# A change to a kernel

A Trainium2 kernel in raw Bass. Each change is traced through the code before it is run; then its result is given, and at the end why.

## The inputs

From the reference program:

~~~python
D_MODEL = 1024
BATCH = 1
SEQ = 512
DEPTH = 1
SSD_EXPAND = 2
D_INNER = SSD_EXPAND * D_MODEL
SSD_HEAD_DIM = 64
SSD_HEADS = D_INNER // SSD_HEAD_DIM
SSD_GROUPS = 8
SSD_STATE = 128
SSD_CONV = 5
SSD_CHUNK = 128
CONV_DIM = D_INNER + 2 * SSD_GROUPS * SSD_STATE
ATTN_HEAD_DIM = 64
ATTN_Q_HEADS = D_MODEL // ATTN_HEAD_DIM
ATTN_KV_HEADS = 4
ATTN_WIDTH = ATTN_Q_HEADS * ATTN_HEAD_DIM
KV_WIDTH = ATTN_KV_HEADS * ATTN_HEAD_DIM
WINDOW = 128
BLOCK = 128
N_BUCKETS = 32
MAX_DISTANCE = 128
D_FF = 4 * D_MODEL
EPS = 1e-6
IN_SPLITS = (D_INNER, CONV_DIM, 2 * SSD_HEADS, ATTN_WIDTH, KV_WIDTH, KV_WIDTH, 2 * D_MODEL)
N_IN = sum(IN_SPLITS)
DEPTH_2 = 2
N_A_LAYERS = DEPTH_2 // 2
N_B_LAYERS = DEPTH_2 - N_A_LAYERS
CHUNK = 128
A_WIDTH = 2 * D_MODEL
A_GROUPS = 8
A_GROUP_CH = A_WIDTH // A_GROUPS
HEAD_DIM = 64
N_Q_HEADS = D_MODEL // HEAD_DIM
N_KV_HEADS = 4
Q_PER_KV = N_Q_HEADS // N_KV_HEADS
B_WIDTH = N_Q_HEADS * HEAD_DIM
KV_WIDTH_2 = N_KV_HEADS * HEAD_DIM
def setup_inputs(seed=0):
    out = dict(first_inputs(seed))
    for name, value in second_inputs(seed + 1).items():
        if name != "x":
            out[name + "_2"] = value
    return out
def setup_inputs(seed=0):
    import zlib
    import numpy as np
    out = dict(_drawn_inputs(seed))
    spreads = {}
    factors = {'attn_sink': 8.0, 'a_ln_g_2': 3.626, 'a_ln_b_2': 8.0}
    for name, (base, spread) in spreads.items():
        noise = np.random.default_rng([zlib.crc32(name.encode()), seed]).standard_normal(out[name].shape)
        drawn = base * np.exp(spread * noise) if base else spread * noise
        out[name] = __import__('jax').numpy.asarray(drawn.astype(out[name].dtype))
    for name, factor in factors.items():
        out[name] = (out[name] * factor).astype(out[name].dtype)
    return out
~~~

## The kernel

This version passes the check below. Parts that the changes do not touch are left out, as marked.

~~~python
from contextlib import ExitStack
import math
import numpy as np
import concourse.bass as bass
from concourse import mybir
F32 = mybir.dt.float32
FR = mybir.dt.float32r
ALU = mybir.AluOpType
ACT = mybir.ActivationFunctionType
AX = mybir.AxisListType
P = 128
TOK = 512
NT = TOK // P
DM = 1024
KT = DM // P
NCOL = 512
# ... lines 17 to 25 left out
P_X0, P_Z, P_KV, P_SSD, P_QG, P_GA, P_AO, P_WO = 0, 2, 12, 13, 17, 21, 23, 25
P_MLP, P_V, P_UZ, P_A2O, P_KV2, P_QZ, P_BO, NPAN = 27, 43, 47, 55, 59, 60, 64, 66
O_X0, O_Z, O_KV, O_SSD, O_QG, O_GA, O_AO, O_WO = 0, 2, 12, 13, 15, 19, 21, 23
O_MLP, O_V, O_UZ, O_A2O, O_KV2, O_QZ, O_BO = 25, 37, 41, 49, 51, 52, 56
# ... lines 30 to 39 left out
class Chain:
    def __init__(self, eng, sem):
        self.eng, self.sem, self.n, self.i, self.n0, self.per = eng, sem, 0, None, 0, 0
# ... lines 43 to 58 left out
def two_blocks(nc, d, out):
    ctx = ExitStack()
    with ctx:
        map_start = (nc.sbuf_base + 31) // 32 * 32
        def at(name, offset, shape, dt=F32):
            return nc.alloc_sbuf_tensor_at(name, shape, dt, offset=map_start + offset)
        def sem(name):
            return ctx.enter_context(nc.semaphore(name))
        KB = 1024
        A0, B0, W0, RAW0, X0, R0, C0 = 0, 32 * KB, 96 * KB, 128 * KB, 144 * KB, 160 * KB, 198 * KB
        a_hi = at("a_hi", A0, [P, KT, TOK], FR)
        a_lo = at("a_lo", A0 + 16 * KB, [P, KT, TOK], FR)
        w_hi = at("w_hi", W0, [P, KT, NCOL], FR)
        w_lo = at("w_lo", W0 + 16 * KB, [P, KT, NCOL], FR)
        raw = at("raw", RAW0, [P, KT, NCOL])
# ... lines 74 to 83 left out
        small = at("small", c_at + 4 * KB + 512, [P, 80])
# ... lines 85 to 144 left out
        junk_q = at("junk_q", R0 + 24 * KB, [P, NCOL])
        f_hi = at("f_hi", B0, [P, 16, TOK], FR)
        f_lo = at("f_lo", B0 + 32 * KB, [P, 16, TOK], FR)
        vv = at("vv", B0 + 32 * KB, [P, NT, DI])
        y2 = at("y2", B0 + 32 * KB, [P, NT, 4, TOK], FR)
        gu = at("gu", R0, [P, NT, NCOL])
        sz2 = at("sz2", R0 + 8 * KB, [P, NT, NCOL])
        ln_g = at("ln_g", R0 + 16 * KB, [P, DI])
        ln_b = at("ln_b", R0 + 24 * KB, [P, DI])
# ... lines 154 to 159 stand in the diff
        rel_dram = nc.dram_tensor("rel_rows", (NQ, P * TOK), F32, kind="Internal").ap()
        raw_landed = [sem(f"raw_landed{q}") for q in range(4)]
        hi_done = sem("hi_done")
        lo_done = sem("lo_done")
        step_done = sem("step_done")
        bank_full = sem("bank_full")
        bank_free = sem("bank_free")
        def one_up(count):
            return count + 1
        def load_quarter(eng, p, q):
# ... lines 170 to 173 left out
            eng.dma_start(raw[:, 2 * q:2 * q + 2, :].rearrange("p k n -> p (k n)"), src) \
               .then_inc(raw_landed[q], 16)
        def make_hi(eng, p, k, first=False):
            if k % 2 == 0:
                eng.wait_ge(raw_landed[k // 2], (p + 1) * 16)
            if not first:
                eng.wait_ge(step_done, (p - 1) * 8 + k + 1)
            eng.activation(w_hi[:, k, :], raw[:, k, :], ACT.Copy).then_inc(hi_done, 1)
        def make_lo(eng, p, k):
# ... lines 183 to 188 stand in the diff
            for m in range(4):
                if first and k == 0 and free_wait:
                    eng.wait_ge(bank_free, (og - 1) * 4 + m + 1)
                if before is not None:
                    before(m)
                c = slice(m * P, m * P + P)
                if feature_major:
                    passes = [(w_hi[:, k, c], act_hi), (w_hi[:, k, c], act_lo), (w_lo[:, k, c], act_hi)]
                else:
                    passes = [(act_hi[:, c], w_hi[:, k, :]), (act_hi[:, c], w_lo[:, k, :]), (act_lo[:, c], w_hi[:, k, :])]
                for n, (lhs, rhs) in enumerate(passes):
                    mm = eng.matmul(mb[m][:, :], lhs, rhs, start=(first and k == 0 and n == 0),
                                    stop=(last and k == KT - 1 and n == 2))
                if m == 3:
                    mm.then_inc(step_done, 1)
                elif last and k == KT - 1:
# ... lines 205 to 212 stand in the diff
                if first and k == 0 and not (feature_major and part[0]):
                    eng.wait_ge(bank_free, (og - 1) * 4 + m + 1)
# ... lines 215 to 224 stand in the diff
                    if end:
                        mm.then_inc(step_done, 1)
                elif last and k == KT - 1 and (end or not feature_major):
                    mm.then_inc(bank_full, 1)
        def wait_full(eng, p, og, m):
            if m < 3:
                eng.wait_ge(bank_full, og * 3 + m + 1)
            else:
                eng.wait_ge(step_done, p * 8 + 8)
# ... lines 234 to 242 left out
        class NormOperand:
            def __init__(self, name, src, outs, tiles=KT, src_col=0, banks=(0, 1)):
                self.src, self.outs, self.tiles, self.src_col, self.banks = src, outs, tiles, src_col, banks
                self.turned, self.hi, self.ready = sem(name + "_turned"), sem(name + "_hi"), sem(name + "_ready")
            def pe(self, eng, ks=None, norm=None):
                for k in ks if ks is not None else range(self.tiles):
                    b = ab[self.banks[k % 2]]
                    if k >= 2:
                        eng.wait_ge(self.ready, (k - 1) * len(self.outs))
                    for m in range(NT):
                        if norm is not None and k == 0:
                            norm.pe_wait(eng, m)
                        c = self.src_col + k * P
                        t = eng.transpose(b[:, m * P:m * P + P], self.src[:, m, c:c + P], ident)
                    t.then_inc(self.turned, 1)
            def act(self, eng, ks=None):
                for k in ks if ks is not None else range(self.tiles):
                    eng.wait_ge(self.turned, k + 1)
                    for gain, hi, lo in self.outs:
                        eng.activation(hi(k), ab[self.banks[k % 2]][:, :], ACT.Copy, scale=gain(k)).then_inc(self.hi, 1)
            def dve(self, eng, ks=None):
                for k in ks if ks is not None else range(self.tiles):
                    eng.wait_ge(self.hi, (k + 1) * len(self.outs))
                    for gain, hi, lo in self.outs:
                        eng.scalar_tensor_tensor(lo(k), ab[self.banks[k % 2]][:, :], gain(k), hi(k).bitcast(F32),
                                                 ALU.mult, ALU.subtract).then_inc(self.ready, 1)
        HALVES = ((0, 1), (2, 3))
        class HalfOperand:
            def __init__(self, name, src, outs, banks=(0, 1)):
                self.src, self.outs, self.banks = src, outs, banks
                self.turned, self.hi, self.ready = sem(name + "_turned"), sem(name + "_hi"), sem(name + "_ready")
            def bank(self, i):
                return ab[self.banks[i % 2]]
            def at(self, i):
                return i % KT, slice(i // KT * 2 * P, i // KT * 2 * P + 2 * P)
            def pe(self, eng, i, norm):
                if i >= 2:
                    eng.wait_ge(self.ready, (i - 1) * len(self.outs))
                for q, m in enumerate(HALVES[i // KT]):
                    if i % KT == 0:
                        norm.pe_wait(eng, m)
                    c = i % KT * P
                    t = eng.transpose(self.bank(i)[:, q * P:q * P + P], self.src[:, m, c:c + P], ident)
                t.then_inc(self.turned, 1)
            def act(self, eng, i):
                k, t = self.at(i)
                eng.wait_ge(self.turned, i + 1)
                for gain, hi, lo in self.outs:
                    eng.activation(hi(k)[:, t], self.bank(i)[:, 0:2 * P], ACT.Copy, scale=gain(k)).then_inc(self.hi, 1)
            def dve(self, eng, i):
                k, t = self.at(i)
                eng.wait_ge(self.hi, (i + 1) * len(self.outs))
                for gain, hi, lo in self.outs:
                    eng.scalar_tensor_tensor(lo(k)[:, t], self.bank(i)[:, 0:2 * P], gain(k), hi(k)[:, t].bitcast(F32),
                                             ALU.mult, ALU.subtract).then_inc(self.ready, 1)
# ... lines 298 to 301 left out
        norm_sq, norm_ms, norm_rs, norm_xn = sem("norm_sq"), sem("norm_ms"), sem("norm_rs"), sem("norm_xn")
        class RowNorm:
            def __init__(self, i, dst, junk_t, s):
                self.i, self.dst, self.junk, self.s = i, dst, junk_t, s
            def act(self, eng, ready):
                for m in range(NT):
                    ready(eng, m)
                    if m:
                        eng.wait_ge(norm_sq, self.i * NT + m)
                    eng.activation(self.junk[:, :], x_res[:, m, :], ACT.Square,
                                   accum_out=small[:, self.s + m:self.s + m + 1]).then_inc(norm_sq, 1)
            def act_one(self, eng, m, ready):
                ready(eng, m)
# ... lines 315 to 332 stand in the diff
                eng.wait_ge(norm_sq, self.i * NT + NT)
                v = small[:, self.s:self.s + NT]
                eng.tensor_scalar(v, v, 1.0 / DM, EPS, ALU.mult, ALU.add).then_inc(norm_ms, 1)
            def pool(self, eng):
                eng.wait_ge(norm_ms, self.i + 1)
                v = small[:, self.s:self.s + NT]
                eng.tensor_tensor(v, v, minus_half.broadcast_to((P, NT)), ALU.pow).then_inc(norm_rs, 1)
            def dve_scale(self, eng):
                eng.wait_ge(norm_rs, self.i + 1)
# ... lines 342 to 346 left out
        minus_half = small[:, 0:1]
        res_sq, res_ms, res_rs, res_new, res_gain = sem("res_sq"), sem("res_ms"), sem("res_rs"), sem("res_new"), sem("res_gain")
        class Residual:
            def __init__(self, i, pan, og, gain_row, s, out_panels=2):
                self.i, self.p, self.og, self.gain_row, self.s, self.np = i, pan, og, gain_row, s, out_panels
            def load_gain(self, eng):
                eng.dma_start(g_row[:, :], row_bcast(d[self.gain_row], 0, DM)).then_inc(res_gain, 16)
            def dve_take(self, eng, n, add=False, og=None, p=None, ms=range(NT)):
                og = self.og + n if og is None else og
                p = self.p + (n + 1) * self.np - 1 if p is None else p
                for m in ms:
                    wait_full(eng, p, og, m)
                    f = fb[:, m, n * NCOL:(n + 1) * NCOL]
                    if add:
                        eng.tensor_tensor(f, f, mb[m][:, :], ALU.add).then_inc(bank_free, 1)
                    else:
                        eng.tensor_copy(f, mb[m][:, :]).then_inc(bank_free, 1)
            def act_sq(self, eng, n, og=None, ms=range(NT)):
                og = self.og + n if og is None else og
                for m in ms:
                    i = n * NT + m
                    eng.wait_ge(bank_free, og * 4 + m + 1)
                    if i:
                        eng.wait_ge(res_sq, self.i * 2 * NT + i)
                    eng.activation(junk_q[:, :], fb[:, m, n * NCOL:(n + 1) * NCOL], ACT.Square,
                                   accum_out=small[:, self.s + i:self.s + i + 1]).then_inc(res_sq, 1)
            def dve_gain(self, eng, ch, n, ms=range(NT)):
                eng.wait_ge(res_gain, 16 * (self.i + 1))
                for m in ms:
# ... lines 376 to 391 stand in the diff
                eng.wait_ge(res_new, self.i * NT + m + 1)
        def row_bcast(ap, off, n):
            return bass.AP(ap.tensor, off, [[0, P], [1, n]])
# ... lines 395 to 426 left out
        def pe_turn(eng, g, part):
            bank = part % 2
            if not (isinstance(g, int) and g == 0 and part < 2):
                eng.wait_ge(aux_free[bank], g * 5 + part // 2)
            eng.wait_ge(silu_done, g * 4 + part + 1)
# ... lines 432 to 471 left out
        class Attention:
            def __init__(self, i, width, o, sink):
                self.b, self.w, self.o, self.sink = 2 * i, width, o, sink
                self.k_hh, self.k_ll = (k_hh0, k_hh1[i]), (k_ll0, k_ll1[i])
                self.q_hl = (q_hl0, q_hl1[i])
            def span(self, c):
                lo = max(c - 1, 0)
# ... lines 479 to 516 left out
            def dve_take_q(self, eng, j):
                for m in range(4):
                    for half in range(2):
                        rows, other = slice(half * HP, half * HP + HP), slice(HP - half * HP, 2 * HP - half * HP)
                        eng.wait_ge(q_hi, j * 8 + (self.b * 8 + 2 * m + half + 1))
                        lo = eng.scalar_tensor_tensor(self.q_hl[half][other, m, :], mb[m][rows, :], 0.125,
                                                      self.q_hl[half][rows, m, :].bitcast(F32), ALU.mult, ALU.subtract)
                    lo.then_inc(bank_free, 1)
            def pe_logits(self, eng, j, t, c, og):
# ... lines 526 to 535 left out
                lo, nb, off = self.span(c)
# ... lines 537 to 541 left out
            def pe_turn_p(self, eng, j, t, c):
                n = j * 32 + (self.b * 32 + t * 4 + c)
                lo, nb, off = self.span(c)
# ... lines 545 to 549 left out
            def pe_values(self, eng, j, t, c):
                half = t // 4
                n = j * 32 + (self.b * 32 + t * 4 + c)
                lo, nb, off = self.span(c)
# ... lines 554 to 563 left out
            def dve_logits(self, eng, j, t):
                for c in range(NT):
                    n = j * 32 + (self.b * 32 + t * 4 + c)
                    lo, nb, off = self.span(c)
# ... lines 568 to 613 left out
            def act_turned(self, eng, j, t, cs=range(NT)):
                for c in cs:
                    n = j * 32 + (self.b * 32 + t * 4 + c)
                    lo, nb, off = self.span(c)
# ... lines 618 to 632 left out
            def dve_out(self, eng, j, t):
# ... lines 634 to 636 left out
                eng.tensor_tensor(o, ab[3][:, 0:NT * HP].rearrange("p (c n) -> p c n", c=NT),
                                  small[:, 56:60].unsqueeze(2).broadcast_to((P, NT, HP)), ALU.mult).then_inc(att_out, 1)
# ... lines 639 to 657 left out
        res1 = Residual(0, P_WO, O_WO, "post_mix", 4, 1)
        norm1 = RowNorm(1, fb, junk, 12)
        op1 = HalfOperand("op1", fb, [to_a(lambda k: col("pre_mlp", k))])
        res2 = Residual(1, 0, 0, "post_mlp", 4, 2)
        norm2 = RowNorm(2, fb, junk, 12)
        op2 = HalfOperand("op2", fb, [to_a(lambda k: col("a_pre", k))])
# ... lines 664 to 723 stand in the diff
        bias_landed = sem("bias_landed")
        bg_landed, g_tanh = sem("bg_landed"), sem("g_tanh")
        ga_tanh, ao_mul = sem("ga_tanh"), sem("ao_mul")
# ... lines 727 to 735 left out
        def ao(k):
            return a_hi[:, k, :], a_lo[:, k, :]
        def bo(k):
# ... lines 739 to 745 left out
        def y23(k):
# ... lines 747 to 771 left out
        def _(pool):
            pool.memset(minus_half, -0.5).then_inc(half_set, 1)
# ... lines 774 to 780 left out
            pool.tensor_tensor(wdt_lo[:, :, :], wdt_raw[:, :, :], wdt_hi[:, :, :].bitcast(F32), ALU.subtract).then_inc(dt_w_lo, 1)
# ... lines 782 to 805 left out
            pool.tensor_tensor(f, f, minus_half.broadcast_to((P, NORMED * NT)), ALU.pow).then_inc(y_rs, 1)
            pool.wait_ge(y_rs, 1)
            for g in range(NORMED):
                norm_group(pool, g)
# ... lines 810 to 820 stand in the diff
            pool.wait_ge(v_ms, 1)
            v = small[:, 60:64]
            pool.tensor_tensor(v, v, minus_half.broadcast_to((P, NT)), ALU.pow).then_inc(v_rs, 1)
# ... lines 824 to 835 stand in the diff
            def hi(p, ks=range(KT), first=False):
                for k in ks:
                    make_hi(act, p, k, first)
# ... lines 839 to 851 left out
            act.activation(wdt_hi[:, :, :], wdt_raw[:, :, :], ACT.Copy).then_inc(dt_w_hi, 1)
# ... lines 853 to 856 left out
            act.activation(dt_t[:, :], ab[2][0:64, :], ACT.Copy).then_inc(dt_act, 1)
            act.wait_ge(dt_dve, 1)
            act.activation(sp_t[2][:, :, :], sp_t[1][:, :, :], ACT.Exp, scale=-1.0).then_inc(dt_act, 1)
# ... lines 860 to 862 left out
            act.activation(cs_sb[:, :, :].rearrange("p c h -> p (c h)"), ab[1][:, 0:256], ACT.Copy).then_inc(dt_act, 1)
# ... lines 864 to 908 left out
            def ssd_act(gp, half):
                g = gp * 2 + half
                last = isinstance(gp, int) and half == 1
# ... lines 912 to 976 left out
            with act.Fori(0, 2) as j:
                act.wait_ge(step_done, 8 * P_QG)
# ... lines 979 to 989 left out
                for m in range(4):
                    act.wait_ge(bank_free, j * 8 + (4 * (O_QG + 1) + m + 1))
                    act.activation(gt[:, m, :], gt[:, m, :], ACT.Tanh, scale=0.5).then_inc(g_tanh, 1)
            for n in range(2):
# ... lines 994 to 1006 left out
                for m in range(4):
                    act.wait_ge(bank_free, 4 * (O_GA + n) + m + 1)
                    c = slice(n * NCOL, (n + 1) * NCOL)
                    act.activation(ga[:, m, c], ga[:, m, c], ACT.Tanh, scale=0.5).then_inc(ga_tanh, 1)
# ... lines 1011 to 1014 left out
                    op_mix.act(act, [k - 3])
            op_mix.act(act, range(4, KT))
            act.wait_ge(op_mix.turned, KT)
# ... lines 1018 to 1028 stand in the diff
                        act.wait_ge(f_ready, one_up(i * 4 + 16 * h))
                        act.activation(relu[:, m, :], mb[m][:, :], ACT.Relu).then_inc(bank_free, 1)
                    make_hi(act, i + (base + 1), 7)
                    for m in range(4):
                        act.wait_ge(f_sq, i * 4 + (16 * h + m + 1))
                        act.activation(f_hi[:, bass.ds(i * 4 + m, 1), :].rearrange("p o t -> p (o t)"), relu[:, m, :], ACT.Copy).then_inc(f_act, 1)
                    for k in range(7):
                        make_hi(act, i + (base + 2), k)
                hi(base + 5, [7])
                hi(base + 6)
                hi(base + 7)
                if h == 1:
# ... lines 1041 to 1053 stand in the diff
                    act.activation(vv[:, m, n * NCOL:(n + 1) * NCOL], mb[m][:, :], ACT.Gelu_apprx_tanh,
                                   accum_out=small[:, 64 + n * 4 + m:65 + n * 4 + m]).then_inc(bank_free, 1)
                hi(P_V + n + 1, [7])
                if n < 3:
                    hi(P_V + n + 2, range(7))
            for k in range(7):
                if k >= 1 and k <= NT:
                    m = k - 1
                    act.wait_ge(*((v_sq, m) if m else (v_mean, 1)))
                    act.activation(junk2[:, :], vv[:, m, :], ACT.Square, bias=small[:, 16 + m:17 + m],
                                   accum_out=small[:, 60 + m:61 + m]).then_inc(v_sq, 1)
# ... lines 1065 to 1075 left out
            def gmlp_act(j):
# ... lines 1077 to 1082 left out
                for k in range(7):
                    make_hi(act, j * 2 + (P_UZ + 3), k)
                    for t in TURN_AT.get(k, ()):
                        act.wait_ge(yt_turned, one_up(j * 4 + t + 1))
                        act.activation(y_dst(j, t, 0), ab[t % 2][:, :], ACT.Copy).then_inc(yt_hi, 1)
# ... lines 1088 to 1090 left out
            gmlp_act(3)
            hi(P_A2O + 1, [7])
            res3.load_gain(act)
# ... lines 1094 to 1102 stand in the diff
            att2.act_v(act)
            with act.Fori(0, 2) as j:
                att2.act_take_k(act, j)
                for k in range(7):
                    make_hi(act, j * 2 + (P_QZ + 1), k)
                att2.act_take_q(act, j, j * 2 + P_QZ, j * 2 + O_QZ)
                make_hi(act, j * 2 + (P_QZ + 1), 7)
                att2.act_heads(act, j, j * 2 + (P_QZ + 2))
                for m in range(4):
                    act.wait_ge(bank_free, j * 8 + (4 * (O_QZ + 1) + m + 1))
                    act.wait_ge(z_gate, one_up(j * 4))
                    act.activation(gt[:, m, :], mix[:, m, bass.ds(j * NCOL, NCOL)], ACT.Tanh, scale=0.5).then_inc(z_tanh, 1)
# ... lines 1115 to 1118 left out
            for n in range(2):
                res4.act_sq(act, n)
        @block.tensor
        def _(pe):
            def panel(p, og, operand, feature_major, ready=None, first=True, last=True, free_wait=True, aux=None, k_off=0):
                for k in range(KT):
                    if ready is not None:
                        pe.wait_ge(*ready(k))
                    h, l = operand(k + k_off)
# ... lines 1128 to 1148 stand in the diff
                op.pe(pe, [0, 1], norm)
                panel(p, og, operand, feature_major, ready=lambda k: (op.ready, (k + 1) * per),
                      aux=lambda k: op.pe(pe, [k + 2]) if k + 2 < KT else None)
# ... lines 1152 to 1154 left out
            for k in range(KT):
                pe.wait_ge(op0.ready, k + 1)
                for n, (l, rr) in enumerate(((wdt_hi, a_hi), (wdt_lo, a_hi), (wdt_hi, a_lo))):
# ... lines 1158 to 1181 left out
            panel(0, 0, ao, True, free_wait=False, aux=dt_under)
# ... lines 1183 to 1194 left out
            def ssd_pe(gp, half):
                g = gp * 2 + half
                last = isinstance(gp, int) and half == 1
# ... lines 1198 to 1214 left out
            def fo(k):
# ... lines 1216 to 1222 left out
            for n in range(2):
                for kp in range(2):
# ... lines 1225 to 1229 left out
                    panel(P_SSD + 2 * n + kp, O_SSD + n, fo, False, ready=lambda k, kp=kp: (op_y.ready, 8 * kp + k + 1),
                          first=(kp == 0), last=(kp == 1), k_off=8 * kp, aux=under)
# ... lines 1232 to 1256 left out
            panel(P_AO, O_AO, bo, False, ready=lambda k: (op_o1.ready, k + 1))
# ... lines 1258 to 1261 left out
                    op_mix.pe(pe, [k - 3])
            panel(P_AO + 1, O_AO + 1, bo, False, aux=turn_mix)
            pe.wait_ge(ao_mul, 8)
# ... lines 1265 to 1275 stand in the diff
                    panel(i + base, i + ob, ao, True)
# ... lines 1277 to 1287 stand in the diff
                def aux(k):
                    if k == 0:
                        pe.wait_ge(v_norm, NT)
# ... lines 1291 to 1307 left out
            with pe.Fori(0, 2) as j:
                panel(j * 2 + (P_UZ + 1), j * 2 + (O_UZ + 1), ao, False)
                panel(j * 2 + (P_UZ + 2), j * 2 + (O_UZ + 2), ao, False, aux=gmlp_under(j))
            panel(P_UZ + 5, O_UZ + 5, ao, False)
            panel(P_UZ + 6, O_UZ + 6, ao, False, aux=gmlp_under(2))
            panel(P_UZ + 7, O_UZ + 7, ao, False)
# ... lines 1314 to 1331 stand in the diff
            norm0.dve_ms(dve)
            norm0.dve_scale(dve)
            dve.wait_ge(par_landed, 16)
            op0.dve(dve)
            t = [x[:, :, :] for x in sp_t]
            bias = par[:, PC["dt_bias"]:PC["dt_bias"] + 64].unsqueeze(1).broadcast_to((P, NT, 64))
# ... lines 1338 to 1354 left out
            dve.tensor_tensor(t[6], ab[0][:, 0:256].rearrange("p (c h) -> p c h", h=64), cs_sb[:, :, :], ALU.subtract).then_inc(dt_dve, 1)
# ... lines 1356 to 1390 left out
            def ssd_group(gp, half):
                g = gp * 2 + half
                last = isinstance(gp, int) and half == 1
# ... lines 1394 to 1533 left out
            for h in range(2):
                base, ob = P_MLP + 8 * h, O_MLP + 6 * h
# ... lines 1536 to 1575 left out
            def y_lo(j):
                for k in range(4):
                    dve.wait_ge(yt_hi, j * 4 + k + 1)
                    dve.tensor_tensor(y_dst(j, k, 1), ab[k % 2][:, :], y_dst(j, k, 0).bitcast(F32), ALU.subtract).then_inc(yt_ready, 1)
# ... lines 1580 to 1590 left out
            dve.wait_ge(step_done, 8 * P_KV2 + 8)
# ... lines 1592 to 1609 left out
                ch.leave(2)
            op_o2.dve(dve)
            res4.dve_take(dve, 0)
# ... lines 1613 to 1621 stand in the diff
    large = 8 + (np.log(np.maximum(n, 1).astype(np.float32) / np.float32(8)) / np.float32(math.log(16)) * np.float32(8)).astype(np.int32)
    bucket = np.where(rel > 0, 16, 0) + np.where(n < 8, n, np.minimum(large, 15))
    hot = np.zeros((33, TOK), np.float32)
# ... lines 1625 to 1730 left out
~~~

## The check

Each version is built for the chip and then run in the instruction-level simulator with its race detector on. The run must end, and the outputs must be finite and agree with the reference within bounds. A version can fail by a data race, a semaphore race, a deadlock, NaN or inf, wrong values, a read of memory that it has not written, or a refusal by the build. The simulator fills memory that was never written with NaN and refuses most reads of bytes that still belong to an earlier tile.

## Change 1, to the kernel above

~~~diff
--- before.py
+++ after.py
@@ -154,6 +154,18 @@
         wsT = at("wsT", R0 + 32 * KB, [P, G, P])
         junk2 = at("junk2", B0, [P, DI])
         ws_cur = at("ws_cur", R0 + 36 * KB, [P, 2, P])
+        class Spare:
+            def __init__(self, name, hi, lo):
+                self.tiles_hi = [at(f"{name}_hi{k}", o, [P, NCOL], FR) for k, o in enumerate(hi)]
+                self.tiles_lo = [at(f"{name}_lo{k}", o, [P, NCOL], FR) for k, o in enumerate(lo)]
+            def hi(self, k):
+                return self.tiles_hi[k][:, :]
+            def lo(self, k):
+                return self.tiles_lo[k][:, :] if k < len(self.tiles_lo) else w_lo[:, k, :]
+        NSP = 6
+        spare1 = Spare("spare1", [B0 + (16 + 2 * k) * KB for k in range(KT)], [B0 + (48 + 2 * k) * KB for k in range(NSP)])
+        spare2 = Spare("spare2", [B0 + 2 * k * KB for k in range(KT)], [B0 + o * KB for o in (34, 36, 38, 42, 44, 46)])
+        spare3 = Spare("spare3", [B0 + o * KB for o in (36, 38, 44, 46, 52, 54, 60, 62)], [R0 + (26 + 2 * k) * KB for k in range(NSP)])
         mb = [ctx.enter_context(nc.psum_tensor(f"main{m}", [P, 512], F32)) for m in range(4)]
         ab = [ctx.enter_context(nc.psum_tensor(f"aux{m}", [P, 512], F32)) for m in range(4)]
         cs_dram = nc.dram_tensor("cs_rows", (2, G, R, TOK), F32, kind="Internal").ap()
@@ -183,6 +195,20 @@
             eng.wait_ge(hi_done, p * 8 + k + 1)
             eng.tensor_tensor(w_lo[:, k, :], raw[:, k, :], w_hi[:, k, :].bitcast(F32),
                               ALU.subtract).then_inc(lo_done, 1)
+        def spare_hi(eng, spare, p, k):
+            if k % 2 == 0:
+                eng.wait_ge(raw_landed[k // 2], (p + 1) * 16)
+            eng.activation(spare.hi(k), raw[:, k, :], ACT.Copy).then_inc(hi_done, 1)
+        def spare_lo(eng, spare, p, k):
+            eng.wait_ge(hi_done, p * 8 + k + 1)
+            if k >= NSP:
+                eng.wait_ge(step_done, (p - 1) * 8 + k + 1)
+            eng.tensor_tensor(spare.lo(k), raw[:, k, :], spare.hi(k).bitcast(F32), ALU.subtract).then_inc(lo_done, 1)
+        def next_hi(eng, p, k):
+            if k % 2 == 0:
+                eng.wait_ge(raw_landed[k // 2], (p + 1) * 16)
+            eng.wait_ge(step_done, (p - 2 if k < NSP else p - 1) * 8 + k + 1)
+            eng.activation(w_hi[:, k, :], raw[:, k, :], ACT.Copy).then_inc(hi_done, 1)
         def main_step(eng, p, k, act_hi, act_lo, feature_major, og, first=True, last=True, free_wait=True,
                       before=None, after=None):
             eng.wait_ge(lo_done, p * 8 + k + 1)
@@ -205,8 +231,10 @@
                     mm.then_inc(bank_full, 1)
                 if after is not None:
                     after(m)
-        def part_step(eng, p, k, act_hi, act_lo, feature_major, og, part, first=True, last=True):
+        def part_step(eng, p, k, act_hi, act_lo, feature_major, og, part, first=True, last=True, spare=None):
             eng.wait_ge(lo_done, p * 8 + k + 1)
+            wh = w_hi[:, k, :] if spare is None else spare.hi(k)
+            wl = w_lo[:, k, :] if spare is None else spare.lo(k)
             t = slice(part[0] * P, part[-1] * P + P)
             end = part[-1] == NT - 1
             for m in range(4) if feature_major else part:
@@ -215,10 +243,10 @@
                 c = slice(m * P, m * P + P)
                 if feature_major:
                     out = mb[m][:, t]
-                    passes = [(w_hi[:, k, c], act_hi[:, t]), (w_hi[:, k, c], act_lo[:, t]), (w_lo[:, k, c], act_hi[:, t])]
+                    passes = [(wh[:, c], act_hi[:, t]), (wh[:, c], act_lo[:, t]), (wl[:, c], act_hi[:, t])]
                 else:
                     out = mb[m][:, :]
-                    passes = [(act_hi[:, c], w_hi[:, k, :]), (act_hi[:, c], w_lo[:, k, :]), (act_lo[:, c], w_hi[:, k, :])]
+                    passes = [(act_hi[:, c], wh), (act_hi[:, c], wl), (act_lo[:, c], wh)]
                 for n, (lhs, rhs) in enumerate(passes):
                     mm = eng.matmul(out, lhs, rhs, start=(first and k == 0 and n == 0), stop=(last and k == KT - 1 and n == 2))
                 if m == 3:
@@ -315,18 +343,16 @@
                 eng.wait_ge(norm_sq, self.i * NT + m)
                 eng.activation(self.junk[:, :], x_res[:, m, :], ACT.Square,
                                accum_out=small[:, self.s + m:self.s + m + 1]).then_inc(norm_sq, 1)
-            def dve_ms_half(self, eng, h):
-                ms = HALVES[h]
-                eng.wait_ge(norm_sq, self.i * NT + ms[-1] + 1)
-                v = small[:, self.s + ms[0]:self.s + ms[-1] + 1]
+            def dve_ms_one(self, eng, m):
+                eng.wait_ge(norm_sq, self.i * NT + m + 1)
+                v = small[:, self.s + m:self.s + m + 1]
                 eng.tensor_scalar(v, v, 1.0, DM * EPS, ALU.mult, ALU.add).then_inc(norm_ms, 1)
-            def pool_half(self, eng, h):
-                ms = HALVES[h]
-                eng.wait_ge(norm_ms, self.i * 2 + h)
-                v = small[:, self.s + ms[0]:self.s + ms[-1] + 1]
-                eng.tensor_tensor(v, v, minus_half.broadcast_to((P, 2)), ALU.pow).then_inc(norm_rs, 1)
+            def pool_one(self, eng, m):
+                eng.wait_ge(norm_ms, self.i * NT - 2 + m)
+                v = small[:, self.s + m:self.s + m + 1]
+                eng.tensor_tensor(v, v, minus_half, ALU.pow).then_inc(norm_rs, 1)
             def dve_scale_one(self, eng, m):
-                eng.wait_ge(norm_rs, self.i * 2 + m // 2)
+                eng.wait_ge(norm_rs, self.i * NT - 2 + m)
                 eng.tensor_scalar(self.dst[:, m, :], x_res[:, m, :], small[:, self.s + m:self.s + m + 1], math.sqrt(DM),
                                   ALU.mult, ALU.mult).then_inc(norm_xn, 1)
             def dve_ms(self, eng):
@@ -376,16 +402,16 @@
                     eng.wait_ge(res_sq, self.i * 2 * NT + n * NT + m + 1)
                     f = fb[:, m, n * NCOL:(n + 1) * NCOL]
                     ch(eng.scalar_tensor_tensor(f, f, math.sqrt(DM), g_row[:, n * NCOL:(n + 1) * NCOL], ALU.mult, ALU.mult))
-            def dve_ms(self, eng, ms):
-                eng.wait_ge(res_sq, self.i * 2 * NT + NT + ms[-1] + 1)
-                v, w = (small[:, self.s + o + ms[0]:self.s + o + ms[-1] + 1] for o in (0, NT))
+            def dve_ms_one(self, eng, m):
+                eng.wait_ge(res_sq, self.i * 2 * NT + NT + m + 1)
+                v, w = (small[:, self.s + o + m:self.s + o + m + 1] for o in (0, NT))
                 eng.scalar_tensor_tensor(v, v, DM * EPS, w, ALU.add, ALU.add).then_inc(res_ms, 1)
-            def pool(self, eng, part, ms):
-                eng.wait_ge(res_ms, self.i * 2 + part + 1)
-                v = small[:, self.s + ms[0]:self.s + ms[-1] + 1]
-                eng.tensor_tensor(v, v, minus_half.broadcast_to((P, len(ms))), ALU.pow).then_inc(res_rs, 1)
-            def dve_add_one(self, eng, m, part):
-                eng.wait_ge(res_rs, self.i * 2 + part + 1)
+            def pool_one(self, eng, m):
+                eng.wait_ge(res_ms, self.i * NT + m + 1)
+                v = small[:, self.s + m:self.s + m + 1]
+                eng.tensor_tensor(v, v, minus_half, ALU.pow).then_inc(res_rs, 1)
+            def dve_add_one(self, eng, m):
+                eng.wait_ge(res_rs, self.i * NT + m + 1)
                 eng.scalar_tensor_tensor(x_res[:, m, :], fb[:, m, :], small[:, self.s + m:self.s + m + 1], x_res[:, m, :],
                                          ALU.mult, ALU.add).then_inc(res_new, 1)
             def wait_new(self, eng, m):
@@ -664,60 +690,83 @@
         res3 = Residual(2, P_A2O, O_A2O, "a_post", 4, 2)
         norm3 = RowNorm(3, fb, junk, 12)
         op3 = HalfOperand("op3", fb, [to_b(lambda k: col("kv_norm", k)), to_a(lambda k: col("b_pre", k))])
-        def act_turn(act, res, norm, op, p, og=None):
-            def next_hi(ks):
-                for k in ks:
-                    make_hi(act, p, k)
-            new = lambda e, m: res.wait_new(e, m)
-            res.act_sq(act, 1, og, HALVES[0])
-            next_hi([4, 5])
-            norm.act_one(act, 0, new)
-            next_hi([6])
-            norm.act_one(act, 1, new)
-            next_hi([7])
-            res.act_sq(act, 1, og, HALVES[1])
-            for i in range(2 * KT):
+        def act_turn(act, res, norm, op, p, spare, og=None):
+            def sq(m):
+                res.act_sq(act, 1, og, [m])
+            def norm_sq_one(m):
+                norm.act_one(act, m, lambda e, m: res.wait_new(e, m))
+            for k in range(NSP):
+                spare_hi(act, spare, p, k)
+            sq(0)
+            for k in range(NSP, KT):
+                spare_hi(act, spare, p, k)
+            norm_sq_one(0)
+            sq(1)
+            norm_sq_one(1)
+            sq(2)
+            op.act(act, 0)
+            op.act(act, 1)
+            norm_sq_one(2)
+            op.act(act, 2)
+            sq(3)
+            op.act(act, 3)
+            op.act(act, 4)
+            norm_sq_one(3)
+            for i in range(5, 2 * KT):
                 op.act(act, i)
-                if i in (2, 3):
-                    norm.act_one(act, i, new)
+                if i >= KT and i < KT + NSP:
+                    next_hi(act, p + 1, i - KT)
         def dve_turn(dve, ch, res, norm, op, **take):
-            res.dve_take(dve, 1, ms=HALVES[0], **take)
-            res.dve_ms(dve, HALVES[0])
-            res.dve_gain(dve, ch, 1, HALVES[0])
-            for m in HALVES[0]:
-                res.dve_add_one(dve, m, 0)
-            res.dve_take(dve, 1, ms=HALVES[1], **take)
-            norm.dve_ms_half(dve, 0)
-            for m in HALVES[0]:
+            def arrive(m):
+                res.dve_take(dve, 1, ms=[m], **take)
+                res.dve_gain(dve, ch, 1, [m])
+            def scale(m):
                 res.wait_new(dve, m)
                 norm.dve_scale_one(dve, m)
+            arrive(0)
+            res.dve_ms_one(dve, 0)
+            res.dve_add_one(dve, 0)
+            arrive(1)
+            norm.dve_ms_one(dve, 0)
+            res.dve_ms_one(dve, 1)
+            scale(0)
+            res.dve_add_one(dve, 1)
+            arrive(2)
+            norm.dve_ms_one(dve, 1)
+            res.dve_ms_one(dve, 2)
+            scale(1)
+            res.dve_add_one(dve, 2)
             op.dve(dve, 0)
             op.dve(dve, 1)
-            res.dve_ms(dve, HALVES[1])
-            res.dve_gain(dve, ch, 1, HALVES[1])
+            arrive(3)
             op.dve(dve, 2)
-            res.dve_add_one(dve, 2, 1)
+            norm.dve_ms_one(dve, 2)
+            res.dve_ms_one(dve, 3)
+            scale(2)
             op.dve(dve, 3)
-            res.dve_add_one(dve, 3, 1)
+            res.dve_add_one(dve, 3)
             op.dve(dve, 4)
             op.dve(dve, 5)
-            norm.dve_ms_half(dve, 1)
-            for m in HALVES[1]:
-                res.wait_new(dve, m)
-                norm.dve_scale_one(dve, m)
-                op.dve(dve, m + 4)
-            for i in range(KT, 2 * KT):
+            norm.dve_ms_one(dve, 3)
+            op.dve(dve, 6)
+            scale(3)
+            for i in range(7, 2 * KT):
                 op.dve(dve, i)
-        def pool_turn(pool, res, norm, p):
+        def pool_turn(pool, res, norm, p, spare):
             for k in range(4):
-                make_lo(pool, p, k)
-            res.pool(pool, 0, HALVES[0])
-            make_lo(pool, p, 4)
-            norm.pool_half(pool, 0)
-            for k in range(5, KT):
-                make_lo(pool, p, k)
-            res.pool(pool, 1, HALVES[1])
-            norm.pool_half(pool, 1)
+                spare_lo(pool, spare, p, k)
+            res.pool_one(pool, 0)
+            for k in range(4, NSP):
+                spare_lo(pool, spare, p, k)
+            norm.pool_one(pool, 0)
+            res.pool_one(pool, 1)
+            norm.pool_one(pool, 1)
+            res.pool_one(pool, 2)
+            norm.pool_one(pool, 2)
+            spare_lo(pool, spare, p, 6)
+            res.pool_one(pool, 3)
+            spare_lo(pool, spare, p, 7)
+            norm.pool_one(pool, 3)
         op_o2 = NormOperand("op_o2", o2, [to_a(half_k)])
         res4 = Residual(3, P_BO, O_BO, "b_post", 4, 1)
         x_again = sem("x_again")
@@ -810,11 +859,11 @@
             f = ssq[:, NORMED * NT:G * NT]
             pool.wait_ge(y_ms, 2)
             pool.tensor_tensor(f, f, minus_half.broadcast_to((P, (G - NORMED) * NT)), ALU.pow).then_inc(y_rs, 1)
-            for res, norm, p0, p1 in ((res1, norm1, P_SSD + 1, P_MLP), (res2, norm2, P_MLP + 1, P_V)):
+            for res, norm, p0, p1, spare in ((res1, norm1, P_SSD + 1, P_MLP, spare1), (res2, norm2, P_MLP + 1, P_V, spare2)):
                 with pool.Fori(p0, p1) as p:
                     for k in range(KT):
                         make_lo(pool, p, k)
-                pool_turn(pool, res, norm, p1)
+                pool_turn(pool, res, norm, p1, spare)
             with pool.Fori(P_V + 1, P_UZ + 1) as p:
                 for k in range(KT):
                     make_lo(pool, p, k)
@@ -824,12 +873,12 @@
             with pool.Fori(P_UZ + 1, P_KV2) as p:
                 for k in range(KT):
                     make_lo(pool, p, k)
-            pool_turn(pool, res3, norm3, P_KV2)
+            pool_turn(pool, res3, norm3, P_KV2, spare3)
             with pool.Fori(P_KV2 + 1, NPAN) as p:
                 for k in range(KT):
                     make_lo(pool, p, k)
             for m in range(NT):
-                res4.pool(pool, m, [m])
+                res4.pool_one(pool, m)
         @block.scalar
         def _(act):
             ch = Chain(act, act_chain)
@@ -1018,11 +1067,10 @@
             res1.load_gain(act)
             hi(P_WO + 1)
             res1.act_sq(act, 0)
-            hi(P_WO + 2, range(4))
-            act_turn(act, res1, norm1, op1, P_WO + 2)
+            act_turn(act, res1, norm1, op1, P_WO + 2, spare1)
             for h in range(2):
                 base, ob = P_MLP + 8 * h, O_MLP + 6 * h
-                hi(base + 1, range(7))
+                hi(base + 1, range(7) if h else [6])
                 with act.Fori(0, 4) as i:
                     for m in range(4):
                         wait_full(act, i + base, i + ob, m)
@@ -1041,13 +1089,14 @@
                     res1.wait_new(act, NT - 1)
                     res2.load_gain(act)
                     res2.act_sq(act, 0, O_MLP + 10)
-                hi(base + 8, range(KT if h == 0 else 4))
-            act_turn(act, res2, norm2, op2, P_MLP + 16, O_MLP + 11)
+                if h == 0:
+                    hi(base + 8)
+            act_turn(act, res2, norm2, op2, P_MLP + 16, spare2, O_MLP + 11)
             act.wait_ge(op2.turned, 2 * KT)
             load(ln_g[:, :], row_bcast(d["ln_g"], 0, DI), ln_landed)
             load(ln_b[:, :], row_bcast(d["ln_b"], 0, DI), ln_landed)
             load(wsT[:, :, :].rearrange("p g t -> p (g t)"), d["w_s_t"], ws_landed)
-            hi(P_V + 1, range(7))
+            hi(P_V + 1, [6])
             for n in range(4):
                 for m in range(4):
                     wait_full(act, P_V + n, O_V + n, m)
@@ -1094,9 +1143,8 @@
             hi(P_A2O + 2)
             hi(P_A2O + 3)
             res3.act_sq(act, 0)
-            hi(P_A2O + 4, range(4))
-            act_turn(act, res3, norm3, op3, P_A2O + 4)
-            hi(P_KV2 + 1)
+            act_turn(act, res3, norm3, op3, P_A2O + 4, spare3)
+            hi(P_KV2 + 1, [6, 7])
             act.wait_ge(step_done, 8 * P_KV2 + 8)
             load(dist[:, :], d["dist"], dist_landed)
             att2.act_take_kv(act, P_KV2, O_KV2)
@@ -1128,21 +1176,19 @@
                     main_step(pe, p, k, h, l, feature_major, og, first, last, free_wait)
                     if aux is not None:
                         aux(k)
-            def tail_panel(p, og, operand, parts, first=True, k_off=0):
-                for k in range(4):
-                    h, l = operand(k + k_off)
-                    main_step(pe, p, k, h, l, False, og, first, True)
-                for part in parts:
-                    for k in range(4, KT):
+            def tail_panel(p, og, operand, first=True, k_off=0, turn=None):
+                for m in range(NT):
+                    for k in range(KT):
                         h, l = operand(k + k_off)
-                        part_step(pe, p, k, h, l, False, og, part, first, True)
-            def head_panel(op, norm, p, og, operand, feature_major):
-                op.pe(pe, 0, norm)
-                op.pe(pe, 1, norm)
+                        part_step(pe, p, k, h, l, False, og, (m,), first, True)
+                        if turn is not None and m == 3 and k in (5, 6):
+                            op, norm = turn
+                            op.pe(pe, k - 5, norm)
+            def head_panel(op, norm, p, og, operand, feature_major, spare):
                 for i in range(2 * KT):
-                    pe.wait_ge(op.ready, (i + 1) * len(op.outs))
+                    pe.wait_ge(op.ready, i * len(op.outs) + 1)
                     h, l = operand(i % KT)
-                    part_step(pe, p, i % KT, h, l, feature_major, og, HALVES[i // KT])
+                    part_step(pe, p, i % KT, h, l, feature_major, og, HALVES[i // KT], spare=spare)
                     if i + 2 < 2 * KT:
                         op.pe(pe, i + 2, norm)
             def turned_panel(op, p, og, operand, feature_major, per=1, norm=None):
@@ -1265,11 +1311,11 @@
             op_mix.pe(pe, [4, 5])
             panel(P_WO, O_WO, ao, False, ready=lambda k: (op_mix.ready, k + 1),
                   aux=lambda k: op_mix.pe(pe, [k + 6]) if k < 2 else None)
-            tail_panel(P_WO + 1, O_WO + 1, ao, HALVES)
+            tail_panel(P_WO + 1, O_WO + 1, ao, turn=(op1, norm1))
             for h in range(2):
                 base, ob = P_MLP + 8 * h, O_MLP + 6 * h
                 if h == 0:
-                    head_panel(op1, norm1, base, ob, ao, True)
+                    head_panel(op1, norm1, base, ob, ao, True, spare1)
                 else:
                     panel(base, ob, ao, True)
                 with pe.Fori(1, 4) as i:
@@ -1277,11 +1323,11 @@
                 for n in range(2):
                     for kp in range(2):
                         if (h, n, kp) == (1, 1, 1):
-                            tail_panel(base + 7, ob + 5, fo, HALVES, first=False, k_off=8)
+                            tail_panel(base + 7, ob + 5, fo, first=False, k_off=8, turn=(op2, norm2))
                             break
                         panel(base + 4 + 2 * n + kp, ob + 4 + n, fo, False, first=(kp == 0), last=(kp == 1), k_off=8 * kp,
                               ready=(lambda k, h=h, kp=kp: (f_ready, one_up(16 * h + 8 * kp + k + 1))))
-            head_panel(op2, norm2, P_V, O_V, ao, False)
+            head_panel(op2, norm2, P_V, O_V, ao, False, spare2)
             with pe.Fori(1, 5) as n:
                 panel(n + P_V, n + O_V, ao, False)
             def gmlp_under(j):
@@ -1314,18 +1360,18 @@
             for n in range(2):
                 for kp in range(2):
                     if (n, kp) == (1, 1):
-                        tail_panel(P_A2O + 3, O_A2O + 1, y23, HALVES, first=False)
+                        tail_panel(P_A2O + 3, O_A2O + 1, y23, first=False, turn=(op3, norm3))
                         break
                     panel(P_A2O + 2 * n + kp, O_A2O + n, y23 if kp else bo, False, first=(kp == 0), last=(kp == 1),
                           ready=(lambda k, kp=kp: (yt_ready, one_up(8 * kp + k + 1))), aux=gmlp_under(3) if (n, kp) == (0, 0) else None)
-            head_panel(op3, norm3, P_KV2, O_KV2, bo, True)
+            head_panel(op3, norm3, P_KV2, O_KV2, bo, True, spare3)
             att2.pe_turn_v(pe, O_KV2)
             with pe.Fori(0, 2) as j:
                 attention(att2, ao, j, j * 2 + P_QZ, j * 2 + O_QZ)
             pe.wait_ge(z_gate, one_up(2 * NT))
             pe.wait_ge(step_done, 8 * P_BO)
             turned_panel(op_o2, P_BO, O_BO, ao, False)
-            tail_panel(P_BO + 1, O_BO + 1, ao, [(m,) for m in range(NT)])
+            tail_panel(P_BO + 1, O_BO + 1, ao)
         @block.vector
         def _(dve):
             ch = Chain(dve, dve_chain)
@@ -1613,9 +1659,9 @@
             res4.dve_gain(dve, ch, 0)
             for m in range(NT):
                 res4.dve_take(dve, 1, ms=[m])
-                res4.dve_ms(dve, [m])
                 res4.dve_gain(dve, ch, 1, [m])
-                res4.dve_add_one(dve, m, m)
+                res4.dve_ms_one(dve, m)
+                res4.dve_add_one(dve, m)
 def rel_onehot():
     rel = np.arange(TOK) - 255
     n = np.abs(rel)
~~~

### Trace

1. Hunks in order.
 - Spare adds fp32r tiles of 2 KB: spare1 hi at B0+16..32, lo at B0+48..60; spare2 hi at B0..16, lo at B0+34,36,38,42,44,46; spare3 hi at B0+36,38,44,46,52,54,60,62, lo at R0+26..38.
 - `spare_hi`, `spare_lo`, `next_hi` touch raw, w_hi, w_lo, hi_done, lo_done, step_done.
 - `part_step` takes wh/wl from w or a spare.
 - RowNorm and Residual go from halves to single rows: norm_ms, norm_rs, res_ms, res_rs, columns of `small`.
 - The three turns are reordered. Pool and Act panel sequences are edited.
 - `tail_panel` runs m outermost and inserts two `op.pe` calls. `head_panel` uses spares and a weaker ready wait.
 - The residual-4 loop on DVE is reordered.

2. Panel bookkeeping on Act. Turn 1 has p=27: spare_hi brings hi_done to 27*8+8, next_hi(28, 0..5) follows, then `hi(base + 1, range(7) if h else [6])` gives k=6 and the loop gives k=7. For h=1, panel 43 is skipped by `if h == 0: hi(base + 8)` and made in turn 2; next_hi(44, 0..5), `hi(P_V + 1, [6])` and the loop's [7] complete 44. Turn 3 has p=59, then next_hi(60, 0..5) and [6, 7]. No panel is missed or doubled. Pool makes lo for 27, 43 and 59 inside the turns and its Fori ranges exclude them.

3. Weight reuse. Does next_hi overwrite w_hi while it is read? For p+1=28, k=3 it waits for step_done 26*8+4; panel 26 is the last reader of w_hi[3], since panel 27 reads spare1. For k=6,7 make_hi waits for panel 27's step. w_lo[6] and w_lo[7] are used by the head: `spare_lo` waits for (p-1)*8+k+1 before writing, and the next make_lo sits behind make_hi, which waited for 27*8+k+1. w_lo[0..5] is written next behind next_hi's wait. All closed.

4. Row counts. norm0 leaves norm_ms at 1. norm1 row 0 makes 2, and `self.i * NT - 2 + m` gives 2; norm1 row 3 makes 5, the wait gives 5; norm2 row 0 makes 6, the wait gives 6; norm3 row 3 makes 13, the wait gives 13. norm_rs runs alike. res_ms gains 4 per residual: res1 1..4, res4 13..16, with wait `self.i * NT + m + 1`. The operands are [P,1] SBUF columns and minus_half is `small[:, 0:1]`, so GpSimd touches no PSUM. Constants and formulas are unchanged.

5. Tail panel 26. Part (0,), k=0..7, gives bank_full at k=7; likewise parts 1 and 2. Part (3,) has `end` true, so every k increments step_done: eight in all. The bank_free wait at k=0 remains where `first` is true. With `first=False` each bank continues the sum left by the preceding panel. Other banks are not cleared, and transposes go into aux banks, so mb[3]'s open group keeps its bits: the Trainium skill's PSUM page limits clearing to the bank written.

6. Do early transposes let the operand be overwritten while the tail reads it? op.pe(0) follows m=3,k=5 and op.pe(1) follows k=6. The skill's tensor-engine page states that matmuls start and complete in program order, so turned=1 implies k≤5 is read. op.act(0) and op.dve(0) write a_hi/a_lo slot 0, the next pair slot 1. Steps 6 and 7 read slots 6 and 7 in turn 1, and f tiles 14 and 15 in turn 2. In turn 3 the operand is y23, whose body is left out. op.act(2) needs turned=3, which PE gives only in the head, after the whole tail.

7. Deadlock walk, turn 1. Act spare_hi 0..5 needs raw only. DVE arrive(0) takes bank 0, Act sq(0), DVE gain and ms, Pool res row 0 after spare_lo 0..3, DVE add(0). Act norm(0), sq(1); DVE arrive(1), norm ms(0), res ms(1); Pool spare_lo 4,5 and norm row 0 permit scale(0); add(1). Act norm(1), sq(2); DVE arrive(2), ms, scale(1). This needs only part 2 of the tail, while PE stands at m=3,k=5 waiting for rows 0 and 1. No cycle.

8. Middle of the turn. Act op.act(0), op.act(1) follow; DVE has done add(2), then op.dve(0), op.dve(1), arrive(3). PE's k=7 has no wait on these, so step_done reaches 26*8+8 and take(3) frees bank 3. Could head i=0 block on that bank? Feature-major part 0 waits for all four banks. take(3) increments bank_free before the gain waits for res_sq, so PE passes step 0, issues op.pe(2), Act passes op.act(2) and reaches sq(3). The suspected circle opens there. Act's preceding norm(2) needs add(2), already done.

9. End of the turn. scale(2) needs Pool norm row 2, which precedes spare_lo 6. add(3) needs res row 3 after spare_lo 6, whose tail step 7 is complete. op.dve(4) follows PE i=2; norm(3) on Act needs add(3); op.act(5) and (6) follow PE i=3 and i=4, with lo_done for k=4 already given. scale(3) needs Pool's norm row 3 after spare_lo 7. op.pe(8), after i=6, waits for rows 2 and 3, and neither scale needs op.pe(8). Last, op.pe(15) follows i=13 and op.dve(15) follows it. next_hi asks raw quarters 0..2 of panel 28, whose predecessors spare_lo 0..5 are done; the loader's wait lines are left out.

10. Weaker ready wait: `i * len(op.outs) + 1`. For op1 and op2 it equals i+1. For op3, i=5 waits for 11; op3's first output is `to_b`, the panel reads bo, and `dve` waited for both hi copies of tile 5 before its first lo. Reuse of an aux bank still waits for (i-1)*len. Closed.

11. Spare1 bytes. They are f_hi tiles 8..15 and f_lo tiles 8..13. The first MLP write there is i=2, after panel 29, long after panel 27's reads. Before the turn, Act has waited `op_mix.turned`, KT, and Pool is behind hi_done 26*8+8. The earlier tenants' placement is left out.

12. Spare2 bytes. The tail reads f_hi 8..15 and f_lo 8..15; the spares lie on tiles 0..7 only. Their last reader is panel 41. spare_lo(1) writes f_lo tile 2 while raw quarter 0 alone would vouch only for steps 0 and 1. The question closes on Pool's own earlier make_lo(42, 7), behind make_hi(42, 7), which waited for 41*8+8. Act has that wait itself. Afterwards vv[:, m, 0] is at B0+32,40,48,56: m=0 and m=1 may be written before all of panel 43 is done, and no spare2 lo tile lies at 32 or 40. The column-block n=1 at +34 and +42 follows the m=3 wait for step_done 43*8+8.

13. Spare3 bytes. Hi tiles are y2[:, m, 2] and y2[:, m, 3]; lo tiles cover R0+26..38, above junk_q's end at R0+26, over the old ln_b end, wsT and ws_cur. The gmlp work in panel P_A2O is behind the step_done chain of P_A2O+2. Whether y23 uses column 2 or 3 of y2 depends on the left-out bodies of `y23` and `y_dst`; the printed lines show no overlap. After the head, Act and DVE wait for `8 * P_KV2 + 8` before attention data.

14. DVE data order. The gain now precedes dve_ms_one, so res_rs through Pool follows a later instruction of DVE's queue than the gain. The take-to-gain dependency goes through bank_free, Act and res_sq. scale writes fb[m] after res_new and norm_rs, and Act's reading of fb[m] was waited for through res_sq. Residual 4 keeps the same chain with waits 13..16. Legal shapes: `wh[:, c]` is [P,128], `wh` is [P,512], both fp32r SBUF.

15. Weighing. No fault follows from the printed lines. The riskiest new access is the spare tiles over live operand storage: for spare2 it closes with the panel 41 wait inside make_hi(42, 7), and the later vv write with the gaps at +32 and +40. The remaining doubt is spare3 over y2, where the deciding lines are absent. The forecast is that the version passes.

Verdict before the run: it passes the check (chance of passing: 82 in 100).

### Result

The version failed with a data race.

~~~text
PsumBankConflict: PSUM bank conflict (core 0): PE WRITE(aux1) and the earlier DVE READ(aux1) both use PSUM bank 5, partitions 0-31, and nothing orders them: the earlier instruction is DVE instruction #1086 and engine PE is only synchronized with DVE instructions through #1085.
Prior Instruction I-14743 : DVE TensorScalarPtr out=[dt.float32r@a_lo_50_set+3840:[[4096, 128], [1, 256]]] in=[dt.float32@aux1_set:[[512, 128], [1, 256]], dt.float32@par_56_set+39:[[448, 128], [1, 1]], dt.float32@a_hi_49_set+3840:[[4096, 128], [1, 256]]] op0=AluOpType.mult reverse0=False op1=AluOpType.subtract reverse1=False apply_transpose=False is_tensor_scalar_addr=False is_scalar_tensor_tensor=True is_tensor_tensor_scan=False negate_second_output=False  update:S[op3_ready]++1
Current Instruction I-10943 :  PE Matmult wait:S[bank_free]>=208 out=[dt.float32@aux1_set:[[512, 128], [1, 128]]] in=[dt.float32@const_55_set:[[400, 128], [1, 128]], dt.float32@vt_sb_103_set+512:[[1024, 128], [1, 128]]] start_tensor_calc=True stop_tensor_calc=True is_transpose=True tile_size=(128, 128) tile_position=(0, 0) 
~~~

## Trying a fix

The message sets a PE transpose into aux1, behind bank_free>=208, against DVE instruction #1086, which reads aux1. 208 is 4 * (51 + 1), with O_KV2 = 51, so the PE line is likely in att2.pe_turn_v. The DVE output a_lo+3840 is 7 * 512 + 256: tile 7, second half, i=15, the second output of op3 and its 32nd ready increment. Change 1 weakened the wait in head_panel to `i * len(op.outs) + 1`: 31 at i=15 instead of 32. Step 10 considered only op.pe's reuse, and no later op.pe covers i=15. PE must see all 32 increments before it reuses aux1 or reads a_lo. One wait after the loop supplies this and keeps the early steps. For op1 and op2 it repeats the 16 already awaited; turned_panel waits for full counts.

~~~diff
--- before.py
+++ after.py
@@ -1192,4 +1192,5 @@
                     if i + 2 < 2 * KT:
                         op.pe(pe, i + 2, norm)
+                pe.wait_ge(op.ready, 2 * KT * len(op.outs))
             def turned_panel(op, p, og, operand, feature_major, per=1, norm=None):
                 op.pe(pe, [0, 1], norm)
~~~

The new wait counts 32 for op3, so the last aux1 read and the last a_lo write both precede pe_turn_v. It cannot close a circle: PE issued the last transpose after i=13, and Act and DVE finish tile 15 without the following PE work. The last step_done is already issued. The remaining risk is a fault in the attention or the residual-4 part that this race hid, chiefly spare3 bytes near left-out tiles. Chance of passing: 86 in 100.

The patched version passed the check.

The run confirms that the wait for all 32 increments clears the reported conflict and that no further fault stops the check; the patched version was not run on a chip. The patch cures the fault. It holds back only PE work that follows the head, and the weaker waits inside the loop stay. For `op1` and `op2` it adds no order. That the transpose belongs to `att2.pe_turn_v` rests on a left-out body, as the try's "likely" says.

## Why change 1 failed

The deciding rule is on the Trainium skill's PSUM page: a PE write and a VectorE read of one bank and quadrant need an order between them. Before the change, the last wait of the head, `(i + 1) * len(op.outs)` at i=15, supplied that order for everything PE did afterwards.

A chip has the same hazard, reported there as `PSUM_COLLISION`. The twelve matmuls of i=15 and the `bank_free` wait lie between PE's wait for 31 and the transpose, with whatever else the left-out body of `pe_turn_v` issues first, and whether the two accesses would really overlap was not run.

The trace in hindsight. Step 10 went wrong. It found the wait of 11 at i=5 and closed with "Reuse of an aux bank still waits for (i-1)*len." That holds only for `op.pe` inside the turn. The last such wait, for `op.pe(15)`, is 14*2 = 28. The step tested i=5 but not i=15, and treated the old wait as a guard of the operand alone.

The printed code showed the loss: `att2.pe_turn_v(pe, O_KV2)` stands directly after the head of `op3`, where no later `op.pe` waits. The body of `pe_turn_v` is left out, but the next user of the aux banks was due to be questioned.

Step 15 therefore ranked the spare tiles as the riskiest access and missed this one. Step 10's claims that op1 and op2 keep the wait i+1, and that the panel needs only `bo`, hold.

To carry over. When a semaphore wait is weakened because the consumer needs only the first of several outputs, compare its last value with the full count. If it falls short, check that some other order covers the next write of any memory that the uncounted instructions still read, and the next access to what they write.
